# A change to a kernel

A Trainium2 kernel in raw Bass for eight cores. Each change is traced through the code before it is run; then its result is given, and at the end why.

## The inputs

From the reference program:

~~~python
D_MODEL = 1024
BATCH = 1
SEQ = 1024
DEPTH = 1
CHUNK = 64
LEFT_CHUNKS = 8
BAND_CHUNKS = LEFT_CHUNKS + 1
BAND = BAND_CHUNKS * CHUNK
MAX_REL = 128
N_REL = (CHUNK - 1) + MAX_REL + 1
CONV_WIDTH = D_MODEL // 2
CONV_KERNEL = 31
ATT_HEADS = 8
ATT_HEAD_DIM = 64
ATT_WIDTH = ATT_HEADS * ATT_HEAD_DIM
MEM_LEN = 256
MEM_HEADS = 4
MEM_HEAD_DIM = 128
MEM_WIDTH = MEM_HEADS * MEM_HEAD_DIM
N_BRANCHES = 3
D_FF = 2816
EPS = 1e-6
MASK_VALUE = -1e30
COL_CONV = 2 * CONV_WIDTH
COL_ATT = 3 * ATT_WIDTH
COL_MEM = MEM_WIDTH
COL_GATE = N_BRANCHES * D_MODEL
IN_COLS = COL_CONV + COL_ATT + COL_MEM + COL_GATE
kernel_name = "chunk_causal_hybrid_conformer_block"
_drawn_inputs = setup_inputs
def setup_inputs(seed: int = 0) -> dict:
    key = jax.random.key(seed)
    ks = jax.random.split(key, 24)
    L = DEPTH
    def nrm(k, shape, scale):
        return jax.random.normal(k, shape, jnp.float32) * scale
    def gain(k, shape):
        return 1.0 + nrm(k, shape, 0.05)
    return {
        "x": nrm(ks[0], (BATCH, SEQ, D_MODEL), 1.0),
        "mem": nrm(ks[1], (BATCH, MEM_LEN, D_MODEL), 1.0),
        "ffn1_norm": gain(ks[2], (L, D_MODEL)),
        "ffn1_w_up": nrm(ks[3], (L, D_MODEL, 2 * D_FF), D_MODEL ** -0.5),
        "ffn1_w_down": nrm(ks[4], (L, D_FF, D_MODEL), D_FF ** -0.5),
        "mix_norm": gain(ks[5], (L, D_MODEL)),
        "mem_norm": gain(ks[6], (L, D_MODEL)),
        "w_in": nrm(ks[7], (L, D_MODEL, IN_COLS), D_MODEL ** -0.5),
        "b_gate": nrm(ks[8], (L, N_BRANCHES * D_MODEL), 0.1),
        "conv_dw_w": nrm(ks[9], (L, CONV_KERNEL, CONV_WIDTH), CONV_KERNEL ** -0.5),
        "conv_dw_b": nrm(ks[10], (L, CONV_WIDTH), 0.02),
        "conv_ln_g": gain(ks[11], (L, CONV_WIDTH)),
        "conv_ln_b": nrm(ks[12], (L, CONV_WIDTH), 0.02),
        "conv_w_pw": nrm(ks[13], (L, CONV_WIDTH, D_MODEL), CONV_WIDTH ** -0.5),
        "att_rel_bias": nrm(ks[14], (L, ATT_HEADS, N_REL), 0.5),
        "att_w_o": nrm(ks[15], (L, ATT_WIDTH, D_MODEL), ATT_WIDTH ** -0.5),
        "mem_w_kv": nrm(ks[16], (L, D_MODEL, 2 * MEM_WIDTH), D_MODEL ** -0.5),
        "mem_w_o": nrm(ks[17], (L, MEM_WIDTH, D_MODEL), MEM_WIDTH ** -0.5),
        "w_out": nrm(ks[18], (L, D_MODEL, D_MODEL), D_MODEL ** -0.5),
        "ffn2_norm": gain(ks[19], (L, D_MODEL)),
        "ffn2_w_up": nrm(ks[20], (L, D_MODEL, 2 * D_FF), D_MODEL ** -0.5),
        "ffn2_w_down": nrm(ks[21], (L, D_FF, D_MODEL), D_FF ** -0.5),
        "final_norm": gain(ks[22], (D_MODEL,)),
    }
def setup_inputs(seed=0):
    import zlib
    import numpy as np
    out = dict(_drawn_inputs(seed))
    spreads = {}
    factors = {'mix_norm': 2.825,
     'mem_norm': 8.0,
     'b_gate': 4.669,
     'conv_dw_b': 15.666,
     'conv_ln_g': 10.698,
     'conv_ln_b': 29.339,
     'ffn2_norm': 3.012}
    for name, (base, spread) in spreads.items():
        noise = np.random.default_rng([zlib.crc32(name.encode()), seed]).standard_normal(out[name].shape)
        drawn = base * np.exp(spread * noise) if base else spread * noise
        out[name] = __import__('jax').numpy.asarray(drawn.astype(out[name].dtype))
    for name, factor in factors.items():
        out[name] = (out[name] * factor).astype(out[name].dtype)
    return out
~~~

## The kernel

This version passes the check below. Parts that the changes do not touch are left out, as marked.

~~~python
from contextlib import ExitStack
import concourse.bass as bass
from concourse import mybir
F32 = mybir.dt.float32
F32R = mybir.dt.float32r
ALU = mybir.AluOpType
ACT = mybir.ActivationFunctionType
AX = mybir.AxisListType
CORES = 8
P = 128
SEQ = 1024
OWN = SEQ // CORES
# ... lines 13 to 21 left out
CONV = 512
CT = CONV // P
# ... lines 24 to 26 left out
HEADS = 8
DH = 64
PAIRS = HEADS // 2
# ... lines 30 to 32 left out
MH = 4
# ... lines 34 to 36 left out
BANK = 512
# ... lines 38 to 44 left out
U_MV = U_MK + MH
U_CONV = U_MV + 4
U_Q = U_CONV + 2 * CT
U_MQ = U_Q + 4
U_K = U_MQ + 4
U_V = U_K + 4
U_GATE = U_V + 4
U_MIX = U_GATE + 24
U_OUT = U_MIX + 12
U_FFN2 = U_OUT + 8
UNITS = U_FFN2 + 6 * GROUPS
RAW = 8
CUT = 4
# ... lines 58 to 63 left out
WEIGHT_SUMS = (((1, 0), "add", (1, 1)), ((1, 1),), ((0, 0), "add", (0, 1)), ((0, 0),),
               ((0, 0), "add", (1, 1)), ((1, 0), "subtract", (0, 0)), ((0, 1), "subtract", (1, 1)))
ROW_SUMS = (((0, 0),), ((1, 0), "subtract", (0, 0)), ((1, 1),), ((0, 1), "subtract", (1, 1)),
# ... lines 67 to 90 left out
C_DWB = C_DW + CT * TAPS
C_LNG = C_DWB + CT
C_LNB = C_LNG + CT
N_PAR = C_LNB + CT
MEM_AT = tuple(range(2, 2 + KT))
MEM_ITEMS = MH // 2
ITEMS = MEM_ITEMS + HEADS
CONV_BRANCH, ATT_BRANCH, MEM_BRANCH = 0, 1, 2
MIX = tuple((b, c) for c in range(2) for b in (CONV_BRANCH, MEM_BRANCH, ATT_BRANCH))
GATE_BANK = (1, 2, 0, 1, 2, 0)
MIX_BANK = (1, 2, 0, 3, 4, 5)
# ... lines 102 to 119 left out
def lo_on_vector(u):
    return u >= U_Q
def raw_slot(u):
    if u < U_WIDE:
        return u % RAW, u - RAW if u >= RAW else None
    i = (u - U_WIDE) % (2 * RAW)
    return (RAW + i if i < RAW else (U_WIDE + i) % RAW), u - 2 * RAW if u >= U_WIDE + RAW else None
# ... lines 127 to 136 stand in the diff
    return (n, 0) if n < MEM_ITEMS else (MEM_ITEMS + (n - MEM_ITEMS) // 2, (n - MEM_ITEMS) % 2)
def ends_product(n):
    return n < MEM_ITEMS or (n - MEM_ITEMS) % 2 == 1
def program(nc, a, y_out):
    bias_rows = nc.dram_tensor("bias_rows", (HEADS, P, LOC), F32, kind="Internal").ap()
    with ExitStack() as ctx:
        def sem(name):
            return ctx.enter_context(nc.semaphore(name))
# ... lines 145 to 182 left out
        into = raw_region()
        into("f_raw", [P, F_RAW, UNIT])
        mem_tok = into("mem_tok", [P, MT, D])
        hi_region, lo_region = region(size([P, CUT, UNIT])), region(size([P, CUT, UNIT]))
        w_hi = hi_region()("w_hi", [P, CUT, UNIT], F32R)
        w_lo = lo_region()("w_lo", [P, CUT, UNIT], F32R)
        into = hi_region()
        f_hi, sums_a = into("f_hi", [P, F_CUT, PIECE], F32R), into("sums_a", [P, SUMS // 2, PIECE])
        into = lo_region()
# ... lines 192 to 195 left out
        mv_1 = fixed("mv_1", [P, BANK])
        h_region = region(2 * size([P, STRASSEN, KT // 2, HN]))
        into = h_region()
        s_hi = into("s_hi", [P, STRASSEN, KT // 2, HN], F32R)
        s_lo = into("s_lo", [P, STRASSEN, KT // 2, HN], F32R)
        into = h_region()
# ... lines 202 to 205 left out
        mk = into("mk", [P, MH, MEM])
        mv = (into("mv_0", [P, BANK]), mv_1)
        w_wide = h_region()("w_wide", [P, 2 * KT, LOC])
        x_region = region(size([P, KT, LOC]))
        into = x_region()
        x = into("x", [P, KT, LOC])
        into = x_region()
        q_tok, mq_tok = into("q_tok", [P, BANK]), into("mq_tok", [P, BANK])
        conv_in = into("conv_in", [P, CT, CROWS])
        qt, mqt = into("qt", [P, PAIRS, P]), into("mqt", [P, MH, P])
# ... lines 216 to 225 stand in the diff
        hid_hi, hid_lo, hid_whole = [], [], []
        for par in range(2):
            into = hid_regions[par]()
            hid_hi.append(into(f"hid_hi{par}", [P, 2, LOC], F32R))
            hid_lo.append(into(f"hid_lo{par}", [P, 2, LOC], F32R))
            into = hid_regions[par]()
            into(f"hid_beside{par}", [P, 2, LOC])
# ... lines 233 to 236 left out
        vals = hid_regions[0]()("vals", [P, LT, BANK])
        keys = hid_regions[1]()("keys", [P, PAIRS, LOC])
        into = hid_regions[1]()
        yt_hi, yt_lo = into("yt_hi", [P, KT, P], F32R), into("yt_lo", [P, KT, P], F32R)
        into = hid_regions[0]()
        y, y_part, h2 = into("y", [P, D]), into("y_part", [P, BANK]), into("h2", [P, D])
        junk = hid_regions[0]()("junk", [P, D])
        act_region = region(4 * size([P, LOC]))
        into = act_region()
        up_gate, up_value = into("up_gate", [P, 2, LOC]), into("up_value", [P, 2, LOC])
        into = act_region()
        sq_sum, std, rstd = into("sq_sum", [P, LOC]), into("std", [P, LOC]), into("rstd", [P, LOC])
        into = act_region()
        squared = [into(f"squared{i}", [P, KT // 2, HN]) for i in range(2)]
        diagonal = act_region()("diagonal", [P, LOC])
        into = act_region()
        bias, probs = into("bias", [P, 2, LOC]), into("probs", [P, 2, LOC])
        into = act_region()
        h2t_hi, h2t_lo = into("h2t_hi", [P, KT, P], F32R), into("h2t_lo", [P, KT, P], F32R)
        silu2 = into("silu2", [P, 2, 2 * P])
        memt_region = region(2 * size([P, KT, MEM]))
        into = memt_region()
        mem_hi, mem_lo = into("mem_hi", [P, KT, MEM], F32R), into("mem_lo", [P, KT, MEM], F32R)
        mem_sq = memt_region()("mem_sq", [P, MT, D])
# ... lines 261 to 267 stand in the diff
        hid2t_lo = into("hid2t_lo", [P, 2, 2, P], F32R)
        out = into("out", [P, D])
        ps = ctx.enter_context(nc.psum_tensor("ps", [P, 8 * BANK], F32))
        ps_banks = ps[:].rearrange("p (b c) -> p b c", b=8)
        def bank(b):
            return ps[:, b * BANK:(b + 1) * BANK]
        def halves(b):
            return ps_banks[:, b:b + 2, 0:HN]
        def split(t):
            return t.rearrange("p (i c) -> p i c", i=2)
        w_loaded = [sem(f"w_loaded{i}") for i in range(2 * RAW)]
        w_hi_done, w_lo_pool, w_lo_dve, w_used = sem("w_hi_done"), sem("w_lo_pool"), sem("w_lo_dve"), sem("w_used")
        const_ready, ident_ready, params_loaded = sem("const_ready"), sem("ident_ready"), sem("params_loaded")
        gain_loaded, direct_done, direct_out = sem("gain_loaded"), sem("direct_done"), sem("direct_out")
        x_loaded = {(k, r): sem(f"x_loaded{k}{r}") for k in range(2) for r in range(2)}
        f_sum_done, f_hi_done, f_lo_done, f_used = sem("f_sum_done"), sem("f_hi_done"), sem("f_lo_done"), sem("f_used")
        gained_done = {(k, r): sem(f"gained_done{k}{r}") for k in range(2) for r in range(2)}
        squared_done, squared_added = sem("squared_done"), sem("squared_added")
        gate_scaled, value_scaled = sem("gate_scaled"), sem("value_scaled")
        row_sum_done, s_hi_done, s_lo_pool, s_lo_dve = (
            sem("row_sum_done"), sem("s_hi_done"), sem("s_lo_pool"), sem("s_lo_dve"))
        mem_loaded, gates_loaded, mask_loaded, gains_loaded = (
            sem("mem_loaded"), sem("gates_loaded"), sem("mask_loaded"), sem("gains_loaded"))
        bias_loaded = [sem("bias_loaded0"), sem("bias_loaded1")]
        rows_stored, y_stored = sem("rows_stored"), sem("y_stored")
        sq_done, sum_done, total_done, std_done = sem("sq_done"), sem("sum_done"), sem("total_done"), sem("std_done")
        row_rcp_done, spread_done, rstd_spread = sem("row_rcp_done"), sem("spread_done"), sem("rstd_spread")
        rstd_done, scaled_done, h_hi_done, h_lo_done = (
            sem("rstd_done"), sem("scaled_done"), sem("h_hi_done"), sem("h_lo_done"))
        first_done, add_done = sem("first_done"), sem("add_done")
        silu_done, prod_done, hid_hi_done, hid_lo_done = (
            sem("silu_done"), sem("prod_done"), sem("hid_hi_done"), sem("hid_lo_done"))
        hid_lo_first = sem("hid_lo_first")
        down_done, acc_done = sem("down_done"), sem("acc_done")
        mem_sq_done, mem_std_done, mem_rstd_done, mem_scaled = (
            sem("mem_sq_done"), sem("mem_std_done"), sem("mem_rstd_done"), sem("mem_scaled"))
        mem_hi_done, mem_lo_done = sem("mem_hi_done"), sem("mem_lo_done")
        mk_out, mv_out, k_out, v_out = sem("mk_out"), sem("mv_out"), sem("k_out"), sem("v_out")
        x_turned, x_tok_done = sem("x_turned"), sem("x_tok_done")
        glu_sig_done, conv_in_done, tap_done, conv_turned = (
            sem("glu_sig_done"), sem("conv_in_done"), sem("tap_done"), sem("conv_turned"))
        ln_sum_done, ln_mean_done, ln_sq_done, ln_std_done = (
# ... lines 310 to 320 stand in the diff
        res_done, res_sq_done, res_sum_done, res_std_done, res_rstd_done = (
            sem("res_done"), sem("res_sq_done"), sem("res_sum_done"), sem("res_std_done"), sem("res_rstd_done"))
        h2_done, h2_turned, h2t_hi_done, h2t_lo_done = (
            sem("h2_done"), sem("h2_turned"), sem("h2t_hi_done"), sem("h2t_lo_done"))
        silu2_done, prod2_done, hid2_turned, hid2t_hi_done, hid2t_lo_done = (
            sem("silu2_done"), sem("prod2_done"), sem("hid2_turned"), sem("hid2t_hi_done"), sem("hid2t_lo_done"))
        gained_out, out_done, out_done_act = sem("gained_out"), sem("out_done"), sem("out_done_act")
        def in_two(t):
            return t.rearrange("p (i c) -> p i c", i=2)
        def raw(u):
            i = raw_slot(u)[0]
            return in_two(w_raw[:, i, :]) if i < RAW else w_wide[:, 2 * (i - RAW):2 * (i - RAW) + 2, 0:PIECE]
        def lo_wait(engine, u):
            engine.wait_ge(w_lo_dve if lo_on_vector(u) else w_lo_pool, lo_count(u))
        def cut_lo(engine, ops, u, done):
            engine.wait_ge(w_hi_done, sum(map(is_cut, range(u + 1))))
            ops.tensor_tensor(in_two(w_lo[:, u % CUT, :]), raw(u), in_two(w_hi[:, u % CUT, :].bitcast(F32)),
                              ALU.subtract).then_inc(done, 1)
# ... lines 339 to 343 left out
        def f_raw_wait(engine, f):
            engine.wait_ge(w_loaded[f % F_RAW], 16 * (f // F_RAW + 1))
# ... lines 346 to 374 left out
        def cut_rows(ops, engine, m, chunk, done):
            engine.wait_ge(s_hi_done, 2 * ROW_ORDER.index(m) + chunk + 1)
            s = slice(2 * chunk, 2 * chunk + 2)
            ops.tensor_tensor(s_lo[:, m, s, :], whole_rows(m, chunk), s_hi[:, m, s, :].bitcast(F32),
                              ALU.subtract).then_inc(done, 1)
        def cut_piece(pool, p):
            pool.wait_ge(f_hi_done, p + 1)
            nc.gpsimd.tensor_tensor(f_lo[:, f_slot(p), :], whole_piece(p)[0], f_hi[:, f_slot(p), :].bitcast(F32),
                                    ALU.subtract).then_inc(f_lo_done, 1)
        def hidden(g, t):
            return hid_whole[g % 2][:, t, :]
        def hidden_lo(ops, engine, g, t, done):
            engine.wait_ge(hid_hi_done, 2 * g + (1 - t) + 1)
            ops.tensor_tensor(hid_lo[g % 2][:, t, :], hidden(g, t), hid_hi[g % 2][:, t, :].bitcast(F32),
                              ALU.subtract).then_inc(done, 1)
        block = ctx.enter_context(nc.Block())
        @block.sync
        def _(sp):
            def load_rows(k, r):
                cols = slice(r * HN, (r + 1) * HN)
                tiles = slice(k * KT // 2, (k + 1) * KT // 2)
# ... lines 396 to 411 left out
            for f in range(F_UNITS):
# ... lines 413 to 416 left out
                sp.dma_start(w_raw[:, f % F_RAW, :], a["weights"][f]).then_inc(w_loaded[f % F_RAW], 16)
            for u in range(UNITS):
                if U_WIDE <= u < U_MIX + 2 * RAW:
                    sp.wait_ge(w_used, U_GATE + (u - U_WIDE) * 3 // 4)
                slot, before = raw_slot(u)
                if before is not None and is_cut(before):
                    lo_wait(sp, before)
# ... lines 424 to 429 left out
                sp.dma_start(raw(u), in_two(a["weights"][F_UNITS + u])).then_inc(w_loaded[slot], 16)
            sp.wait_ge(out_done, 1)
            sp.dma_start(y_out[:, 0:BANK], out[:, 0:BANK]).then_inc(y_stored, 16)
# ... lines 433 to 465 left out
        def _(pe):
            def step(dst, stationary, moving, start, stop):
                (sh, sl), (mh, ml) = stationary, moving
                nc.tensor.matmul(dst, sh, mh, start=start, stop=False)
                nc.tensor.matmul(dst, sh, ml, start=False, stop=False)
                return nc.tensor.matmul(dst, sl, mh, start=False, stop=stop)
            def both(hi, lo, *at):
                return hi[at], lo[at]
            ALL = slice(None)
            def weight(u, at_col, width):
                s = (ALL, u % CUT, slice(at_col, at_col + width))
                return both(w_hi, w_lo, *s)
            def rows(k, half):
                return both(h_hi, h_lo, ALL, k, slice(half * HN, (half + 1) * HN))
# ... lines 480 to 487 left out
            def spread_factors():
                pe.wait_ge(spread_done, 1)
                for r in range(LT):
                    to = 6 * BANK + r * P
# ... lines 492 to 514 left out
            def up(g, j):
# ... lines 516 to 525 left out
                for k in range(KT // 2):
                    if g == 1 and k % 2 == 0:
                        row_lo_wait(pe, m, k // 2)
                    mm = step(bank(j % 4)[:, 0:HN], both(f_hi, f_lo, ALL, f_slot(p), slice(k * P, (k + 1) * P)),
                              both(s_hi, s_lo, ALL, m, k), k == 0, k == KT // 2 - 1)
# ... lines 531 to 534 left out
            def down(g, d):
# ... lines 536 to 557 left out
                for k in range(2):
                    slot = f_slot(piece_down(g, d // 4, k))
                    for half in range(2):
                        a_hid = both(hid_hi[g % 2], hid_lo[g % 2], ALL, k, slice(half * HN, (half + 1) * HN))
                        mm = step(pair((d + 2) % 4, half),
                                  both(f_hi, f_lo, ALL, slot, slice(d % 4 * P, (d % 4 + 1) * P)),
# ... lines 564 to 580 left out
            for t in range(MH):
                u = U_MK + t
                lo_wait(pe, u)
                pe.wait_ge(acc_done, KT * (GROUPS - 1) + 6 + t // 2 + 1)
                for k in range(KT):
                    mm = step(bank(t)[:, 0:MEM], weight(u, k * P, P), both(mem_hi, mem_lo, ALL, k), k == 0, k == KT - 1)
# ... lines 587 to 590 left out
            for j in range(4):
                u = U_MV + j
                lo_wait(pe, u)
                for i in range(2):
                    k = 2 * j + i
                    for m in range(MT):
                        mm = step(bank(6 + m), both(mem_hi, mem_lo, ALL, k, slice(m * P, (m + 1) * P)),
                                  weight(u, i * BANK, BANK), k == 0, k == KT - 1)
                mm.then_inc(w_used, 1)
            for t in range(CT):
                pe.wait_ge(mk_out, t + 1)
                for i in range(2):
                    u = U_CONV + 2 * t + i
                    pe.wait_ge(w_loaded[raw_slot(u)[0]], 16 * raw_count(u))
                    for k in range(KT):
                        if t == 0 and i == 0:
                            pe.wait_ge(scaled_done, k + 1)
                        mm = nc.tensor.matmul(bank(t)[:, i * GATE_AT:i * GATE_AT + CROWS],
                                              w_raw[:, raw_slot(u)[0], k * P:(k + 1) * P], scaled[1][:, k, HN - CROWS:HN],
# ... lines 610 to 618 left out
            def own(k):
                return both(h_hi, h_lo, ALL, k, slice(BACK, LOC))
            def project(b, u, j):
                lo_wait(pe, u)
                for i in range(2):
                    k = 2 * j + i
                    mm = step(bank(b), own(k), weight(u, i * BANK, BANK), k == 0, k == KT - 1)
# ... lines 626 to 632 left out
            for j in range(4):
                project(4, U_Q + j, j)
# ... lines 635 to 638 left out
            for t in range(PAIRS):
                u = U_K + t
                lo_wait(pe, u)
# ... lines 642 to 645 left out
                for k in range(KT):
                    for half in range(2):
                        mm = step(pair(t % 2, half), weight(u, k * P, P), rows(k, half), k == 0, k == KT - 1)
# ... lines 649 to 652 left out
            for j in range(4):
                u = U_V + j
                lo_wait(pe, u)
                for i in range(2):
                    k = 2 * j + i
                    for r in range(LT):
                        if k == 0 and r == LT - 1:
                            pe.wait_ge(k_out, 3)
                        mm = step(bank(V_BANK[r]), both(h_hi, h_lo, ALL, k, slice(r * P, (r + 1) * P)),
                                  weight(u, i * BANK, BANK), k == 0, k == KT - 1)
                mm.then_inc(w_used, 1)
                if j == 0:
                    pe.wait_ge(tap_done, CT * TAPS)
                    for t in range(CT):
                        mm = nc.tensor.transpose(bank(1)[:, t * P:(t + 1) * P], conv[:, t, :], ident[:])
                    mm.then_inc(conv_turned, 1)
                if j == 2:
                    pe.wait_ge(ln_done, 1)
                    pe.wait_ge(k_out, PAIRS)
                    for t in range(CT):
# ... lines 673 to 675 left out
            def gate(n):
                p, j = n // 4, n % 4
                if j == 0:
                    if p == 1:
                        pe.wait_ge(ct_done, CT)
# ... lines 681 to 687 left out
            def scores(n):
                if n == 0:
                    pe.wait_ge(v_out, 1)
                elif n <= MEM_ITEMS:
# ... lines 692 to 694 left out
                if n < MEM_ITEMS:
# ... lines 696 to 699 left out
                else:
                    h = n - MEM_ITEMS
                    r, t = slice(DH * (h % 2), DH * (h % 2 + 1)), h // 2
# ... lines 703 to 706 left out
            def turn_probs(n):
# ... lines 708 to 712 left out
                for i in range(2 * MT if n < MEM_ITEMS else LT):
                    to = 5 * BANK + i * P
                    mm = nc.tensor.transpose(ps[:, to:to + P], probs[:, n % 2, i * P:(i + 1) * P], ident[:])
                mm.then_inc(p_turned, 1)
            def values(n):
                m, _ = probs_of(n)
                at_col = m % 2 * 2 * P
                pe.wait_ge(pt_out, n + 1)
# ... lines 721 to 727 stand in the diff
                        for s in range(MT):
                            mm = nc.tensor.matmul(bank(7)[:, at_col + e * P:at_col + (e + 1) * P],
                                                  mv[s][:, h * P:(h + 1) * P], pt[m % 2][:, e, s * P:(s + 1) * P],
                                                  start=s == 0, stop=s == MT - 1)
                else:
                    t = m - MEM_ITEMS
                    for s in range(LT):
                        mm = nc.tensor.matmul(bank(7)[:, at_col:at_col + 2 * P], vals[:, s, t * P:(t + 1) * P],
# ... lines 736 to 750 stand in the diff
                    scores(n)
                for i in range(2):
                    if 2 + 2 * n + i < 4 * len(MIX):
                        gate(2 + 2 * n + i)
                if n >= 1:
# ... lines 756 to 767 stand in the diff
            def turn_y(c):
                pe.wait_ge(y_done, 3 * c + 3)
                for i in range(4):
                    k = 4 * c + i
                    mm = nc.tensor.transpose(bank(6 + c)[:, i * P:(i + 1) * P], y[:, k * P:(k + 1) * P], ident[:])
                mm.then_inc(y_turned, 1)
            turn_y(0)
# ... lines 775 to 781 left out
            for n, (c, j) in enumerate(OUT_ORDER):
# ... lines 783 to 790 left out
                u = U_OUT + n
                lo_wait(pe, u)
                for i in range(2):
                    k = 2 * j + i
                    mm = step(bank(c), both(yt_hi, yt_lo, ALL, k), weight(u, i * BANK, BANK), k == 0, k == KT - 1)
                mm.then_inc(w_used, 1)
            def up2(g, js):
                for j in js:
# ... lines 799 to 803 left out
                    lo_wait(pe, u)
                    for i in range(2):
                        k = 2 * j + i
                        mm = step(bank(2 + g % 2), both(h2t_hi, h2t_lo, ALL, k), weight(u, i * BANK, BANK),
# ... lines 808 to 817 left out
            def down2(g):
                pe.wait_ge(hid2t_lo_done, g + 1)
                for c in range(2):
# ... lines 821 to 823 left out
                    lo_wait(pe, u)
                    for i in range(2):
                        mm = step(bank(c), both(hid2t_hi, hid2t_lo, ALL, g % 2, i), weight(u, i * BANK, BANK),
# ... lines 827 to 839 left out
        def _(act):
            cut_to = [0]
            def split_hi(n):
                for u in filter(is_cut, range(cut_to[0], min(n, UNITS))):
                    act.wait_ge(w_loaded[raw_slot(u)[0]], 16 * raw_count(u))
                    if u >= CUT:
                        act.wait_ge(w_used, cut_before(u) + 1)
                    else:
                        act.wait_ge(f_used, min(len(ALL_PIECES) - F_CUT + 2 * (u + 1), len(ALL_PIECES)))
                    nc.scalar.activation(in_two(w_hi[:, u % CUT, :]), raw(u), ACT.Copy).then_inc(w_hi_done, 1)
                cut_to[0] = max(cut_to[0], n)
            def after(u):
                split_hi(u + CUT)
                act.wait_ge(w_used, u + 1)
            def copy(dst, src, done, scale=1.0):
                nc.scalar.activation(dst, src, ACT.Copy, scale=scale).then_inc(done, 1)
            def first_squares(k, r):
# ... lines 857 to 859 left out
                tiles, cols = slice(k * KT // 2, (k + 1) * KT // 2), slice(r * HN, (r + 1) * HN)
# ... lines 861 to 870 left out
            def deviation():
                act.wait_ge(total_done, 2)
                nc.scalar.activation(split(std[:]), halves(4), ACT.Sqrt, bias=eps[:],
                                     scale=1.0 / D).then_inc(std_done, 1)
            def round_rows(i):
                half, k = 1 - i // KT, i % KT
                act.wait_ge(scaled_done, i + 1)
                copy(h_hi[:, k, half * HN:(half + 1) * HN], scaled[half][:, k, :], h_hi_done)
            def load_table(function):
                nc.scalar.activation(spare[:], eps[:], function)
            gain = slice(C_FFN1, C_FFN1 + KT)
# ... lines 882 to 885 left out
            def round_pieces(n):
                for p in range(pieces_cut[0], min(n, len(ALL_PIECES))):
# ... lines 888 to 894 left out
                    copy(f_hi[:, f_slot(p), :], src, f_hi_done)
                pieces_cut[0] = max(pieces_cut[0], min(n, len(ALL_PIECES)))
            def begin_results(g, j):
# ... lines 898 to 900 left out
                for tile, half, sign in FIRST[j // 2]:
                    e = nc.scalar.activation(result(j % 2, tile, half), bank(j % 4)[:, 0:HN], ACT.Copy,
                                             scale=sign)
                e.then_inc(first_done, 1)
            def round_rows_1(m):
                for chunk in range(2):
# ... lines 907 to 910 left out
                    copy(s_hi[:, m, 2 * chunk:2 * chunk + 2, :], whole_rows(m, chunk), s_hi_done)
# ... lines 912 to 925 left out
            copy(rstd1[:], ps[:, 6 * BANK:6 * BANK + LOC], rstd_done)
# ... lines 927 to 947 left out
            def round_hidden_1(g, t):
                act.wait_ge(prod_done, 2 * g + (1 - t) + 1)
                copy(hid_hi[g % 2][:, t, :], hidden(g, t), hid_hi_done)
# ... lines 951 to 975 left out
            split_hi(U_MK + 1)
# ... lines 977 to 982 left out
            for k in range(KT):
                act.wait_ge(acc_done, KT * (GROUPS - 1) + k + 1)
                squares(k)
                if k == 3:
                    split_hi(U_MK + 2)
            split_hi(U_MK + CUT)
            deviation()
            split_hi(U_MK + 1 + CUT)
            def keep_memory_keys(t):
                act.wait_ge(w_used, U_MK + t + 1)
                copy(mk[:, t, :], bank(t)[:, 0:MEM], mk_out)
            for i in range(2 * KT):
                round_rows(i)
                if i % 2 == 1:
                    split_hi(U_MK + i // 2 + 2 + CUT)
                    if 1 <= i // 2 <= MH:
                        keep_memory_keys(i // 2 - 1)
            after(U_MV + 3)
            for m in range(MT):
                copy(mv[m][:], bank(6 + m), mv_out)
            def load_bias(h):
                if h >= 2:
                    act.wait_ge(max_done, MEM_ITEMS + h - 1)
# ... lines 1006 to 1010 left out
            for t in range(CT):
                after(U_CONV + 2 * t + 1)
# ... lines 1013 to 1018 left out
            def turned_queries(n, dst):
                act.wait_ge(q_turned, n + 1)
                copy(dst[:].rearrange("p t c -> p (t c)"), bank(6 + n), qt_out)
            after(U_Q + 3)
            copy(q_tok[:], bank(4), q_out, scale=DH ** -0.5)
            after(U_MQ + 3)
            copy(mq_tok[:], bank(5), q_out, scale=P ** -0.5)
            turned_queries(0, qt)
            for t in range(PAIRS):
                after(U_K + t)
                copy(split(keys[:, t, :]), halves(2 * (t % 2)), k_out)
# ... lines 1030 to 1034 left out
            nc.scalar.activation(conv_tok[:], bank(1), ACT.Copy, accum_out=lcol[:, 0:1]).then_inc(ln_sum_done, 1)
            act.wait_ge(ln_mean_done, 1)
            nc.scalar.activation(ct[:].rearrange("p t c -> p (t c)"), bank(1), ACT.Square, bias=lcol[:, 1:2],
                                 accum_out=lcol[:, 2:3]).then_inc(ln_sq_done, 1)
            act.wait_ge(ln_sq_done, 1)
            nc.scalar.activation(lcol[:, 3:4], lcol[:, 2:3], ACT.Sqrt, bias=eps[:],
                                 scale=1.0 / CONV).then_inc(ln_std_done, 1)
            load_table(ACT.Silu)
            after(U_V + 2)
            act.wait_ge(ln_turned, 1)
            for t in range(CT):
                nc.scalar.activation(ct[:, t, :], bank(2)[:, t * P:(t + 1) * P], ACT.Silu,
# ... lines 1047 to 1053 stand in the diff
            def exps(n):
                c = 2 * (n % 2)
                act.wait_ge(max_done, n + 1)
                if n < MEM_ITEMS:
                    for e in range(2):
                        i = nc.scalar.activation(probs[:, n % 2, e * MEM:(e + 1) * MEM],
                                                 bank(3)[:, e * MEM:(e + 1) * MEM], ACT.Exp,
# ... lines 1061 to 1066 left out
            def probs_out(n):
                m, e = probs_of(n)
                act.wait_ge(p_turned, n + 1)
                if m >= 2:
                    act.wait_ge(pv_done, m - 1)
                if n < MEM_ITEMS:
                    copy(pt[m % 2][:, :, 0:MEM], split(bank(5)), pt_out)
                else:
                    copy(pt[m % 2][:, e, :], ps[:, 5 * BANK:5 * BANK + LOC], pt_out)
            def round_out(m):
# ... lines 1077 to 1087 stand in the diff
                    if MEM_ITEMS <= n < HEADS:
                        load_bias(n)
                split_hi(min(U_GATE + 2 + 2 * n + 1, U_MIX - 1) + CUT)
                if n >= 1:
                    probs_out(n - 1)
                if n >= 2 and ends_product(n - 2):
                    round_out(probs_of(n - 2)[0])
            def gate_cols(i):
                b, c = MIX[i]
# ... lines 1097 to 1112 stand in the diff
            def own_square(n, c):
                act.wait_ge(res_done, 2 * n + c + 1)
                s = slice(c * BANK, (c + 1) * BANK)
                nc.scalar.activation(junk[:, s], x_tok[:, s], ACT.Square,
                                     accum_out=xcol[:, n, c:c + 1]).then_inc(res_sq_done, 1)
            def own_deviation(n):
                act.wait_ge(res_sum_done, n + 1)
# ... lines 1120 to 1122 left out
            def round_own(c):
                act.wait_ge(h2_turned, c + 1)
                copy(h2t_hi[:, 4 * c:4 * c + 4, :].rearrange("p k c -> p (k c)"), bank(4 + c), h2t_hi_done)
            split_hi(U_OUT + 5 + CUT)
            load_table(ACT.Sqrt)
            split_hi(U_OUT + 6 + CUT)
            round_own(0)
            own_square(0, 0)
            split_hi(U_OUT + 8 + CUT)
            round_own(1)
            split_hi(U_FFN2 + 1 + CUT)
            own_square(0, 1)
            own_deviation(0)
            split_hi(U_FFN2 + 2 + CUT)
            load_table(ACT.Silu)
            def round_hidden(g):
# ... lines 1139 to 1141 left out
                copy(hid2t_hi[:, g % 2, :, :].rearrange("p i c -> p (i c)"), bank(6 + g % 2)[:, 0:2 * P],
                     hid2t_hi_done)
            for g in range(GROUPS):
                if g >= 1:
                    split_hi(up_unit(U_FFN2, g, 1) + CUT)
# ... lines 1147 to 1155 left out
            split_hi(UNITS - 1)
            round_hidden(GROUPS - 1)
            split_hi(UNITS)
# ... lines 1159 to 1163 left out
            s = slice(BANK, 2 * BANK)
            copy(out[:, s], out[:, s], out_done_act, scale=xcol[:, 1, 4:5])
# ... lines 1166 to 1168 left out
        def _(dve):
            cut_to = [0]
            def split_lo(n):
                for u in range(cut_to[0], min(n, UNITS)):
                    if is_cut(u) and lo_on_vector(u):
                        cut_lo(dve, nc.vector, u, w_lo_dve)
                cut_to[0] = max(cut_to[0], n)
            def cut(dst, whole, hi, done):
                nc.vector.tensor_tensor(dst, whole, hi.bitcast(F32), ALU.subtract).then_inc(done, 1)
# ... lines 1178 to 1185 left out
            def normalise():
                for half in (1, 0):
                    s = slice(half * HN, (half + 1) * HN)
# ... lines 1189 to 1193 left out
                    for k in range(KT + 1):
# ... lines 1195 to 1199 left out
                        if k > 0:
                            dve.wait_ge(h_hi_done, i)
                            cut(h_lo[:, k - 1, s], scaled[half][:, k - 1, :], h_hi[:, k - 1, s], h_lo_done)
            sums_made = [0]
            def make_sums(n):
                for p in range(sums_made[0], min(n, len(ALL_PIECES))):
# ... lines 1206 to 1217 left out
                    nc.vector.tensor_tensor(sum_of(q), b0, b1,
                                            ALU.add if op == "add" else ALU.subtract).then_inc(f_sum_done, 1)
                sums_made[0] = max(sums_made[0], min(n, len(ALL_PIECES)))
            def sum_rows(m):
# ... lines 1222 to 1227 left out
                for c in range(2):
                    s = slice(2 * c, 2 * c + 2)
                    nc.vector.tensor_tensor(row_sums[:, i % 3, s, :], gained_block(*first)[:, s, :],
                                            gained_block(*second)[:, s, :],
                                            ALU.add if op == "add" else ALU.subtract).then_inc(row_sum_done, 1)
            def add_results(g, j):
                m, part = j // 2, j % 2
                dve.wait_ge(f_used, piece_up(g, j) + 1)
                for e, block_at in enumerate(ADDED[m]):
# ... lines 1237 to 1243 left out
                    nc.vector.tensor_tensor(c, c, bank(j % 4)[:, 0:HN],
                                            ALU.subtract if m in SUBTRACTED else ALU.add).then_inc(add_done, 1)
# ... lines 1246 to 1302 left out
            def cut_memory(k):
                dve.wait_ge(mem_hi_done, k + 1)
                nc.vector.scalar_tensor_tensor(
# ... lines 1306 to 1308 left out
                    op0=ALU.mult, op1=ALU.subtract).then_inc(mem_lo_done, 1)
            def add_down(g, d):
# ... lines 1311 to 1313 left out
                nc.vector.scalar_tensor_tensor(out=split(x[:, d, :]), in0=halves(2 * ((d + 2) % 4)), scalar=0.5,
                                               in1=split(x[:, d, :]), op0=ALU.mult, op1=ALU.add).then_inc(acc_done, 1)
# ... lines 1316 to 1367 left out
            for c in range(2):
                dve.wait_ge(x_turned, c + 1)
                nc.vector.tensor_copy(x_tok[:, c * BANK:(c + 1) * BANK], bank(6 + c)).then_inc(x_tok_done, 1)
            taps_of = [[] for _ in range(CT)]
            def taps(count, tiles):
                while count and any(len(n) < TAPS for n in taps_of[:tiles]):
# ... lines 1374 to 1389 left out
            for t in range(CT):
                if t == CT - 1:
                    split_lo(U_Q + 2)
# ... lines 1393 to 1395 left out
                if t == CT - 1:
                    split_lo(U_Q + CUT)
                else:
                    taps((10, 16, 10)[t], t + 1)
            for u in range(U_Q, U_K):
                split_lo(u + 1 + CUT)
                taps(3, CT)
            for u in range(U_K, U_V):
                taps(16, CT)
                split_lo(u + 1 + CUT)
            taps(CT * TAPS, CT)
            dve.wait_ge(ln_sum_done, 1)
            nc.vector.tensor_scalar(lcol[:, 1:2], lcol[:, 0:1], -1.0 / CONV, None, ALU.mult).then_inc(ln_mean_done, 1)
            dve.wait_ge(ln_std_done, 1)
            nc.vector.reciprocal(lcol[:, 4:5], lcol[:, 3:4]).then_inc(ln_rstd_done, 1)
# ... lines 1411 to 1418 stand in the diff
                if r == 2:
                    split_lo(U_GATE + CUT)
                nc.vector.tensor_copy(vals[:, r, :], bank(V_BANK[r])).then_inc(v_out, 1)
            def maxima(n):
                c = 2 * (n % 2)
                dve.wait_ge(qk_done, n + 1)
                if n < MEM_ITEMS:
                    nc.vector.tensor_reduce(stat[:, 0, c:c + 2], split(bank(3)), AX.X, ALU.max,
                                            negate=True).then_inc(max_done, 1)
                else:
                    h = n - MEM_ITEMS
                    dve.wait_ge(bias_masked, h + 1)
                    dve.wait_ge(p_turned, n - 1)
                    nc.vector.tensor_tensor_reduce(split(probs[:, n % 2, :]), halves(3), split(bias[:, h % 2, :]), -1.0,
                                                   BIG, ALU.add, ALU.min, stat[:, 0, c:c + 1]).then_inc(max_done, 1)
            def normalise_probs(n):
                c = 2 * (n % 2)
                w = 2 if n < MEM_ITEMS else 1
                dve.wait_ge(exp_done, n + 1)
                nc.vector.reciprocal(stat[:, 2, c:c + w], stat[:, 1, c:c + w]).then_inc(rcp_done, 1)
                dve.wait_ge(rcp_done, n + 1)
                for e in range(w):
# ... lines 1441 to 1456 stand in the diff
            def logits(i):
                dve.wait_ge(w_used, U_GATE + 4 * i + 4)
                if i == 0:
                    dve.wait_ge(gates_loaded, 16)
                s = gates[:, gate_cols(i)]
                nc.vector.tensor_tensor(s, bank(GATE_BANK[i]), s, ALU.add).then_inc(logits_done, 1)
            for n in range(ITEMS + 1):
                if n < ITEMS:
                    maxima(n)
                split_lo(min(U_GATE + 2 + 2 * n + 1, U_MIX - 1) + CUT)
                if n < ITEMS:
# ... lines 1468 to 1475 stand in the diff
                sig, src = gates[:, gate_cols(i)], bank(MIX_BANK[i])
                dve.wait_ge(w_used, U_MIX + 2 * i + 2)
                dve.wait_ge(sig_done, i + 1)
                if i % 3 == 0:
                    nc.vector.tensor_tensor(y[:, s], sig, src, ALU.mult).then_inc(y_done, 1)
                else:
                    dve.wait_ge(y_done, i)
                    nc.vector.tensor_tensor(y_part[:], sig, src, ALU.mult).then_inc(y_part_done, 1)
                    dve.wait_ge(y_part_done, i - i // 3)
                    nc.vector.tensor_tensor(y[:, s], y[:, s], y_part[:], ALU.add).then_inc(y_done, 1)
            def cut_y(c):
                dve.wait_ge(yt_hi_done, c + 1)
# ... lines 1488 to 1499 stand in the diff
            def add_out(c):
                s = slice(c * BANK, (c + 1) * BANK)
                dve.wait_ge(w_used, U_OUT + 6 + 2 * c)
                nc.vector.tensor_tensor(x_tok[:, s], x_tok[:, s], bank(c), ALU.add).then_inc(res_done, 1)
                dve.wait_ge(res_done, c + 1)
                if c == 0:
                    dve.wait_ge(gains_loaded, 32)
                nc.vector.tensor_tensor(h2[:, s], x_tok[:, s], g_ffn2[:, s], ALU.mult).then_inc(h2_done, 1)
            def cut_own(c):
                s = slice(4 * c, 4 * c + 4)
                dve.wait_ge(h2t_hi_done, c + 1)
                cut(h2t_lo[:, s, :].rearrange("p k c -> p (k c)"), bank(4 + c),
# ... lines 1512 to 1520 left out
            split_lo(U_OUT + 5 + CUT)
# ... lines 1522 to 1524 left out
            split_lo(U_OUT + 7 + CUT)
            own_partial(0)
            cut_own(1)
            split_lo(U_FFN2 + CUT)
            own_factor(0)
            split_lo(U_FFN2 + 1 + CUT)
            def cut_hidden(g):
                dve.wait_ge(hid2t_hi_done, g + 1)
                cut(hid2t_lo[:, g % 2, :, :].rearrange("p i c -> p (i c)"), bank(6 + g % 2)[:, 0:2 * P],
                    hid2t_hi[:, g % 2, :, :].rearrange("p i c -> p (i c)"), hid2t_lo_done)
            for g in range(GROUPS):
                if g >= 1:
                    split_lo(up_unit(U_FFN2, g, 1) + CUT)
                    cut_hidden(g - 1)
                split_lo(up_unit(U_FFN2, g, 3) + CUT)
# ... lines 1540 to 1545 left out
            split_lo(UNITS - 1)
            cut_hidden(GROUPS - 1)
            split_lo(UNITS)
            for c in range(2):
                s = slice(c * BANK, (c + 1) * BANK)
# ... lines 1551 to 1558 left out
            nc.vector.tensor_scalar(out[:, 0:BANK], out[:, 0:BANK], xcol[:, 1, 4:5], None, ALU.mult).then_inc(out_done, 1)
def stream(inputs):
    import numpy as np
    def cut(w, rows, width):
        w = np.asarray(w)
        r, c = w.shape
        b = w.reshape(r // rows, rows // P, P, c // width, width)
        return b.transpose(0, 3, 2, 1, 4).reshape(r // rows, c // width, P, rows // P * width)
    def stationary(w):
        return list(cut(w, D, P)[0])
    def moving(w):
        b = cut(w, 2 * P, BANK)
# ... lines 1571 to 1577 left out
    a0, m0 = 2 * CONV, 2 * CONV + 3 * HEADS * DH
    g0 = m0 + MH * P
    width = HEADS * DH
    def ffn(up, down, units_of_up):
        gate, value = np.split(up[0], 2, axis=1)
        down = cut(down[0], 2 * P, BANK)
        return interleave([units_of_up(gate[:, s], value[:, s]) for s in
                           (slice(2 * P * g, 2 * P * (g + 1)) for g in range(GROUPS))], list(down))
    def tiles(gate, value):
        return [t for pair in zip(stationary(gate)[::-1], stationary(value)[::-1]) for t in pair]
    mem_keys, mem_values = np.split(inputs["mem_w_kv"][0], 2, axis=1)
# ... lines 1589 to 1594 left out
    for b, c in MIX:
        units += moving(w_in[:, g0 + b * D + c * BANK:g0 + b * D + (c + 1) * BANK])
    branches = {b: inputs[n][0] for b, n in ((CONV_BRANCH, "conv_w_pw"), (MEM_BRANCH, "mem_w_o"), (ATT_BRANCH, "att_w_o"))}
    for b, c in MIX:
        units += moving(branches[b][:, c * BANK:(c + 1) * BANK])
# ... lines 1600 to 1605 left out
def kernel(**inputs):
# ... lines 1607 to 1612 left out
    params = np.concatenate(
        [columns(inputs[n].reshape(-1)) for n in ("ffn1_norm", "mix_norm", "mem_norm")]
        + [inputs["conv_dw_w"][0].reshape(TAPS, CT, P).transpose(2, 1, 0).reshape(P, CT * TAPS)]
# ... lines 1616 to 1632 left out
    for core in range(CORES):
# ... lines 1634 to 1650 left out
~~~

## The check

Each version is built for the chip and then run in the instruction-level simulator with its race detector on. The run must end, and the outputs must be finite and agree with the reference within bounds. A version can fail by a data race, a semaphore race, a deadlock, NaN or inf, wrong values, a read of memory that it has not written, or a refusal by the build. The simulator fills memory that was never written with NaN and refuses most reads of bytes that still belong to an earlier tile.

## Change 1, to the kernel above

~~~diff
--- before.py
+++ after.py
@@ -127,10 +127,14 @@
 def raw_count(u):
     return ((F_UNITS // F_RAW if raw_slot(u)[0] < F_RAW else 0)
             + sum(raw_slot(v)[0] == raw_slot(u)[0] for v in range(u + 1)))
+PLAIN = ((U_CONV, U_Q), (U_MIX, U_OUT))
 def is_cut(u):
-    return not U_CONV <= u < U_Q
+    return not any(start <= u < end for start, end in PLAIN)
 def cut_before(u):
-    return u - CUT - (U_Q - U_CONV) if U_Q <= u < U_Q + CUT else u - CUT
+    for start, end in PLAIN:
+        if end <= u < end + CUT:
+            return u - CUT - (end - start)
+    return u - CUT
 def lo_count(u):
     return sum(is_cut(v) and lo_on_vector(v) == lo_on_vector(u) for v in range(u + 1))
 def probs_of(n):
@@ -216,10 +220,9 @@
         glu_sig = into("glu_sig", [P, 2, CROWS])
         conv = into("conv", [P, CT, P])
         conv_tok = into("conv_tok", [P, CONV])
-        om_hi, om_lo = into("om_hi", [P, MH, P], F32R), into("om_lo", [P, MH, P], F32R)
+        om = into("om", [P, MH, P])
         into = x_region()
         ct = into("ct", [P, CT, P])
-        ct_hi, ct_lo = into("ct_hi", [P, CT, P], F32R), into("ct_lo", [P, CT, P], F32R)
         both_hid_at = at[0]
         hid_regions = [region(4 * size([P, LOC])) for _ in range(2)]
         assert at[0] - both_hid_at == size([P, KT, LOC])
@@ -261,7 +264,7 @@
         row_sums = memt_region()("row_sums", [P, 3, KT // 2, HN])
         into = memt_region()
         pt = [into(f"pt{i}", [P, 2, LOC]) for i in range(2)]
-        o_hi, o_lo = into("o_hi", [P, PAIRS, P], F32R), into("o_lo", [P, PAIRS, P], F32R)
+        o = into("o", [P, PAIRS, P])
         into = memt_region()
         hid2 = into("hid2", [P, 2, 2 * P])
         hid2t_hi = into("hid2t_hi", [P, 2, 2, P], F32R)
@@ -310,11 +313,10 @@
             sem("ln_sum_done"), sem("ln_mean_done"), sem("ln_sq_done"), sem("ln_std_done"))
         ln_rstd_done, ln_done, ln_turned, ct_done = (
             sem("ln_rstd_done"), sem("ln_done"), sem("ln_turned"), sem("ct_done"))
-        ct_hi_done, ct_lo_done = sem("ct_hi_done"), sem("ct_lo_done")
         q_out, q_turned, qt_out = sem("q_out"), sem("q_turned"), sem("qt_out")
         bias_masked, qk_done, max_done, exp_done = sem("bias_masked"), sem("qk_done"), sem("max_done"), sem("exp_done")
         rcp_done, norm_done, p_turned, pt_out = sem("rcp_done"), sem("norm_done"), sem("p_turned"), sem("pt_out")
-        pv_done, o_hi_done, o_lo_done = sem("pv_done"), sem("o_hi_done"), sem("o_lo_done")
+        pv_done, o_done = sem("pv_done"), sem("o_done")
         logits_done, sig_done, y_part_done, y_done = (
             sem("logits_done"), sem("sig_done"), sem("y_part_done"), sem("y_done"))
         y_turned, yt_hi_done, yt_lo_done = sem("y_turned"), sem("yt_hi_done"), sem("yt_lo_done")
@@ -721,7 +723,7 @@
                 if m == 0:
                     pe.wait_ge(v_out, 4)
                 else:
-                    pe.wait_ge(o_lo_done, m)
+                    pe.wait_ge(o_done, m)
                 if n < MEM_ITEMS:
                     for e in range(2):
                         h = 2 * n + e
@@ -736,15 +738,15 @@
                                               pt[m % 2][:, :, s * P:(s + 1) * P], start=s == 0, stop=s == LT - 1)
                 mm.then_inc(pv_done, 1)
             def branch(i):
-                operand = {CONV_BRANCH: (ct_hi, ct_lo), MEM_BRANCH: (om_hi, om_lo), ATT_BRANCH: (o_hi, o_lo)}[MIX[i][0]]
+                operand = {CONV_BRANCH: ct, MEM_BRANCH: om, ATT_BRANCH: o}[MIX[i][0]]
                 if i < 3:
                     pe.wait_ge(logits_done, 4 + i)
                 for j in range(2):
                     u = U_MIX + 2 * i + j
-                    lo_wait(pe, u)
+                    pe.wait_ge(w_loaded[raw_slot(u)[0]], 16 * raw_count(u))
                     for k in range(2):
-                        mm = step(bank(MIX_BANK[i]), both(*operand, ALL, 2 * j + k), weight(u, k * BANK, BANK),
-                                  j == 0 and k == 0, j == 1 and k == 1)
+                        mm = nc.tensor.matmul(bank(MIX_BANK[i]), operand[:, 2 * j + k, :], raw(u)[:, k, :],
+                                              start=j == 0 and k == 0, stop=j == 1 and k == 1)
                     mm.then_inc(w_used, 1)
             for n in range(ITEMS + 1):
                 if n < ITEMS:
@@ -756,12 +758,11 @@
                     turn_probs(n - 1)
                 if n >= 2 and ends_product(n - 2):
                     values(n - 2)
-            pe.wait_ge(ct_lo_done, 1)
             branch(0)
             values(ITEMS - 1)
-            pe.wait_ge(o_lo_done, MEM_ITEMS)
+            pe.wait_ge(o_done, MEM_ITEMS)
             branch(1)
-            pe.wait_ge(o_lo_done, MEM_ITEMS + PAIRS)
+            pe.wait_ge(o_done, MEM_ITEMS + PAIRS)
             branch(2)
             branch(3)
             branch(4)
@@ -1047,7 +1048,6 @@
                                      scale=params[:, C_LNG + t:C_LNG + t + 1],
                                      bias=params[:, C_LNB + t:C_LNB + t + 1]).then_inc(ct_done, 1)
             act.wait_ge(ct_done, CT)
-            copy(ct_hi[:], ct[:], ct_hi_done)
             load_table(ACT.Exp)
             after(U_V + 3)
             split_hi(U_GATE + 2 + CUT)
@@ -1077,11 +1077,11 @@
                 act.wait_ge(pv_done, m + 1)
                 b = bank(7)[:, m % 2 * 2 * P:(m % 2 + 1) * 2 * P]
                 if m < MEM_ITEMS:
-                    copy(om_hi[:, 2 * m:2 * m + 2, :], split(b), o_hi_done)
+                    copy(om[:, 2 * m:2 * m + 2, :], split(b), o_done)
                 else:
                     t = m - MEM_ITEMS
-                    nc.scalar.activation(o_hi[0:DH, t, :], b[0:DH, 0:P], ACT.Copy)
-                    copy(o_hi[DH:P, t, :], b[DH:P, P:2 * P], o_hi_done)
+                    nc.scalar.activation(o[0:DH, t, :], b[0:DH, 0:P], ACT.Copy)
+                    copy(o[DH:P, t, :], b[DH:P, P:2 * P], o_done)
             for n in range(ITEMS + 1):
                 if n < ITEMS:
                     exps(n)
@@ -1097,16 +1097,13 @@
                 return slice(b * D + c * BANK, b * D + (c + 1) * BANK)
             for i in range(len(MIX)):
                 if i == 2:
-                    split_hi(U_MIX + 2 + CUT)
                     round_out(probs_of(ITEMS - 1)[0])
-                if i >= 2:
-                    split_hi(U_MIX + i + 1 + CUT)
+                split_hi(U_OUT + i - 1)
                 act.wait_ge(logits_done, i + 1)
                 nc.scalar.activation(gates[:, gate_cols(i)], gates[:, gate_cols(i)], ACT.Sigmoid).then_inc(sig_done, 1)
             def round_y(c):
                 act.wait_ge(y_turned, c + 1)
                 copy(yt_hi[:, 4 * c:4 * c + 4, :].rearrange("p k c -> p (k c)"), bank(6 + c), yt_hi_done)
-            split_hi(U_MIX + 9 + CUT)
             round_y(0)
             split_hi(U_OUT + 2 + CUT)
             round_y(1)
@@ -1411,8 +1408,6 @@
             dve.wait_ge(ln_rstd_done, 1)
             nc.vector.tensor_scalar(conv_tok[:], conv_tok[:], lcol[:, 1:2], lcol[:, 4:5], ALU.add,
                                     ALU.mult).then_inc(ln_done, 1)
-            dve.wait_ge(ct_hi_done, 1)
-            cut(ct_lo[:], ct[:], ct_hi[:], ct_lo_done)
             split_lo(U_GATE + 2)
             dve.wait_ge(w_used, U_V + 4)
             for r in range(LT):
@@ -1441,16 +1436,6 @@
                     s = probs[:, n % 2, e * MEM:(e + 1) * MEM] if n < MEM_ITEMS else probs[:, n % 2, :]
                     i = nc.vector.tensor_scalar(s, s, stat[:, 2, c + e:c + e + 1], None, ALU.mult)
                 i.then_inc(norm_done, 1)
-            def cut_out(m):
-                dve.wait_ge(o_hi_done, m + 1)
-                b = bank(7)[:, m % 2 * 2 * P:(m % 2 + 1) * 2 * P]
-                if m < MEM_ITEMS:
-                    cut(om_lo[:, 2 * m:2 * m + 2, :], split(b), om_hi[:, 2 * m:2 * m + 2, :], o_lo_done)
-                else:
-                    t = m - MEM_ITEMS
-                    for r, s in ((slice(0, DH), slice(0, P)), (slice(DH, P), slice(P, 2 * P))):
-                        i = nc.vector.tensor_tensor(o_lo[r, t, :], b[r, s], o_hi[r, t, :].bitcast(F32), ALU.subtract)
-                    i.then_inc(o_lo_done, 1)
             def gate_cols(i):
                 b, c = MIX[i]
                 return slice(b * D + c * BANK, b * D + (c + 1) * BANK)
@@ -1468,8 +1453,6 @@
                     normalise_probs(n)
                 if n % 2 == 0 and n >= 2:
                     logits(n // 2 - 1)
-                if n >= 2 and ends_product(n - 2):
-                    cut_out(probs_of(n - 2)[0])
             logits(len(MIX) - 1)
             def mix(i):
                 s = slice(MIX[i][1] * BANK, (MIX[i][1] + 1) * BANK)
@@ -1488,12 +1471,11 @@
                 s = slice(4 * c, 4 * c + 4)
                 cut(yt_lo[:, s, :].rearrange("p k c -> p (k c)"), bank(6 + c),
                     yt_hi[:, s, :].rearrange("p k c -> p (k c)"), yt_lo_done)
-            split_lo(U_MIX + 1 + CUT)
-            cut_out(probs_of(ITEMS - 1)[0])
+            dve.wait_ge(pv_done, MEM_ITEMS + PAIRS)
             for i in range(len(MIX)):
                 if i == 5:
                     cut_y(0)
-                split_lo(U_MIX + 2 * i + 1 + CUT)
+                split_lo(U_OUT + i - 1)
                 mix(i)
             split_lo(U_OUT + 1 + CUT)
             cut_y(1)
~~~

### Trace

1. Hunks in order, with no judgement yet.
- `PLAIN`, `is_cut`, `cut_before`: units `U_MIX..U_OUT-1` join `U_CONV..U_Q-1` as uncut. `lo_count` and the `w_hi_done` targets change with them from `U_OUT` on.
- Allocations: `om` and `o` replace hi/lo pairs; `ct_hi` and `ct_lo` go.
- Semaphores: `ct_hi_done`, `ct_lo_done`, `o_hi_done` and `o_lo_done` go; `o_done` comes.
- `values`: waits on `o_done`, bank 7.
- `branch`: single matmuls on `raw(u)`, waiting on `w_loaded`.
- PE tail: the `ct_lo_done` wait is gone; `o_done` gates branches 1 and 2.
- ACT: `round_out` writes `om`/`o`; the `split_hi` schedule becomes `U_OUT + i - 1`.
- DVE: the `ct` cut and `cut_out` are removed; a `pv_done` wait is added; `split_lo(U_OUT + i - 1)`.

2. Unit numbers. The start of the unit list is left out. The differences are printed: 8 conv units, 4 each of Q, MQ, K and V, 24 gates, 12 mix units, 8 out units. With `U_MK` = 0, which the `u < CUT` branch of `split_hi` suggests, `U_CONV`=8, `U_Q`=16, `U_GATE`=32, `U_MIX`=56, `U_OUT`=68, `U_FFN2`=76.

3. Does a cut slot keep its right predecessor? For u=68, `cut_before` gives 68-4-12=52, and both have slot 0 modulo 4. For u=71 it gives 55, slot 3. For u=72 the range `end <= u < end + CUT` is left and the answer is 68. For u=16 it gives 4. `U_MIX` units never reach the function, because `split_hi` filters by `is_cut`. ACT waits `w_used` >= 53 before writing slot 0 for unit 68, and PE increments `w_used` once per unit in unit order. `cut_lo` waits `w_hi_done`, so the lo slot inherits that wait. Producers and consumers both compute their counts from `is_cut`.

4. Are the new operands legal? `raw(u)` is a [P, 2, 512] fp32 view of `w_raw` or `w_wide`, and `raw(u)[:, k, :]` is the same 512 columns that `weight(u, k * BANK, BANK)` copied from. Output is [128, 512] fp32, one bank. `operand[:, 2 * j + k, :]` runs over 0, 1, 2, 3, inside CT, MH and PAIRS, all 4. Stationary and moving are both in SBUF and fp32. `start` is set only at j=0,k=0 and `stop` only at j=1,k=1. Each branch has its own bank from `MIX_BANK`, so no group clears another's written bits.

5. Is the weight in memory when PE reads it? `pe.wait_ge(w_loaded[raw_slot(u)[0]], 16 * raw_count(u))` asks for the full 16 of that load and its predecessors in the slot. The next load of the slot is u+16: for unit 56 it is unit 72. The printed loader has `if before is not None and is_cut(before): lo_wait(sp, before)`, and for 56 `is_cut` is now false. Lines 424 to 429, where an uncut predecessor must be handled, are left out. Conv units 8 to 15 already need that case, since PE reads their slots directly before loads 16 to 23. The hidden condition cannot be read, so this stays a residual risk, for both bytes and semaphore.

6. `ct` is now read by PE in branches 0 and 3. Who orders ACT's Silu writes before it? The `ct_lo_done` wait is gone, but `gate(n)` with p=1, j=0 has `pe.wait_ge(ct_done, CT)`. That gate, n=4, is issued at loop trip 1, long before `branch(0)`. Four Silu activations each increment `ct_done`, and CT is 4, so all are complete.

7. Do other tenants overwrite `ct` before branch 3? It sits at the start of `x_region`, on the bytes of `x` and of `q_tok`. `q_tok` is written before the Silu stage and not again in printed lines. The other tenants follow in the q_tok list: `mq_tok`, `conv_in`, `qt` and onward. Their second 2 KiB and beyond no longer meet `ct`. `om` takes the first half of the old pair's bytes, so it also does not move onto a neighbour. `o` likewise follows `pt`: `hid2`, its turned pair and `out` take 512+512+512+1024 floats, which with LOC=640 is the two `pt` tiles exactly.

8. Attention output. ACT writes `om` once per memory item, and `o` in two activations with the increment on the second. ScalarE's queue is strict FIFO, and completion of the second covers the first. `branch(1)` waits `o_done` 2, `branch(2)` waits 6. MIX order is conv, mem, att, so the matching operands are used. `round_out` runs for m=0,1,2,3,4 at trips 2, 3, 5, 7, 9 and m=5 at i=2, giving 6.

9. Bank 7. PE's `values` for m waits `o_done` >= m, so ACT has finished reading products 0 to m-1 before PE writes the bank, as the Trainium skill's PSUM page requires per bank and quadrant. ACT waits `pv_done` m+1 before reading. DVE no longer touches the bank until `cut_y(1)`, behind `yt_hi_done`.

10. Waits that left with `cut_out`. `y` and `y_part` lie in `hid_regions[0]` on `vals`. `mix(0)` waits only `w_used` U_MIX+2, which `branch(0)` meets before `values(ITEMS - 1)` reads `vals`. Could `mix(0)` overwrite them? The new `dve.wait_ge(pv_done, MEM_ITEMS + PAIRS)` asks for 6; products end at n=0,1,3,5,7,9, six increments. The overwrite is held back.

11. Removing the `ct_hi_done` wait on DVE lets the `vals` copies start earlier. They still follow `w_used` U_V+4. ACT may then be reading bank 2; is that in `V_BANK`? The constant is left out, but PE writes transposes into banks 1 and 2 in the middle of the V groups, so neither can hold an open V group.

12. Deadlock, by hand. PE: `branch(0)` needs `logits_done` 4; DVE issues `logits(5)` before its `pv_done` wait. `values(9)` needs `pt_out` 10 from ACT's trip 10 and `o_done` 5, from trip 9. ACT at i=0 and i=1 calls `split_hi(67)` and `split_hi(68)`, which cut nothing; at i=2 it rounds first, then `split_hi(69)` waits for load 68. That load's pace is `U_GATE + (u - U_WIDE) * 3 // 4`; with `U_WIDE` no lower than `U_GATE` it is at most 59, met at the latest inside branch 1, which needs nothing later from ACT. At i=5 ACT cuts 71, pace at most 61, met at the latest inside branch 2, whose `o_done` 6 came at i=2.

13. DVE tail. At i=2 it cuts lo 68 after ACT's hi; at i=5 `cut_y(0)` waits `yt_hi_done` 1. ACT reaches `round_y(0)` after its loop, `turn_y(0)` needs `y_done` 3 from mixes 0 to 2. No cycle. ACT's next `split_hi(U_OUT + 6)` reaches unit 73 and needs `w_used` 70, that is out units 68 and 69. Their lo parts were made at i=2 and i=3, and their yt half at i=5. Those units' order within `OUT_ORDER` is left out.

14. Weighing. No printed line gives a fault. Numerically, full fp32 products replace a three-term split. The riskiest new access is PE reading `raw(u)` of mix units while loads 72 to 83 reuse those slots; its arrival side is closed by the `w_loaded` wait, and its release side rests on the unseen uncut-predecessor branch that conv units already need. The `ct` read is closed by `pe.wait_ge(ct_done, CT)`, and the `vals` overwrite by the `pv_done` wait. The forecast is a pass, with a data race on the raw slots as the main alternative.

Verdict before the run: it passes the check (chance of passing: 82 in 100).

### Result

The version passed the check. It also gave the right result on a Trainium2 chip.

## Why change 1 passed

A near version failed with a data race:

~~~text
RaceCondition: Single-core race (core 0)
WRITE(y_109) without proper synchronization with prior op READ(vals_105) which is PE instruction #3672, but this WRITE is only synchronized with PE instructions through #3671.
Prior Instruction I-5401 :  PE Matmult wait:S[o_done]>=5 out=[dt.float32@ps_set+3840:[[4096, 128], [1, 256]]] in=[dt.float32@pt1_131_set:[[1280, 128], [640, 2], [1, 128]], dt.float32@vals_105_set+384:[[2560, 128], [1, 128]]] start_tensor_calc=True stop_tensor_calc=False tile_size=(128, 128) tile_position=(0, 0) 
[cut]
~~~

From that version to this one:

~~~diff
--- before.py
+++ after.py
@@ -1472,4 +1472,5 @@
                 cut(yt_lo[:, s, :].rearrange("p k c -> p (k c)"), bank(6 + c),
                     yt_hi[:, s, :].rearrange("p k c -> p (k c)"), yt_lo_done)
+            dve.wait_ge(pv_done, MEM_ITEMS + PAIRS)
             for i in range(len(MIX)):
                 if i == 5:
~~~

The easiest place to break is the hand-over of `hid_regions[0]` from `vals` to `y`. The old `cut_out(probs_of(ITEMS - 1)[0])` waited for `o_hi_done` at 6, and ACT raised that only after `pv_done` 6. DVE therefore could not enter the mix loop before the last value product. The change deletes that call. `mix(0)` waits for `w_used` U_MIX + 2 and `sig_done` 1, and both can be met before PE finishes `values(ITEMS - 1)`, which PE issues after `branch(0)`.

The new `dve.wait_ge(pv_done, MEM_ITEMS + PAIRS)` asks for 2 + 4 = 6. The six products end at n = 0, 1, 3, 5, 7 and 9, so the sixth increment comes from that last product.

The near version differs only by lacking this line. Its message names a write of `y_109` against a read of `vals_105`. The Matmult waits for `o_done` 5, writes PSUM column 3840 (bank 7 plus 256) and reads `vals` at 384, which is m = 5, t = 3, s = 0. The write is ordered only through PE #3671, likely the last matmul of `branch(0)`; #3672 is this read. The write is the multiply in `mix(0)`: it fills the first 512 columns of `y`, which cover 384 to 511, and every later write of `y` waits for `w_used` U_MIX + 4 or more, which PE raises only after this product.

The deciding rule comes from code and message: bytes that another engine reads may be rewritten only behind a wait that covers their last reader. The near version on a chip: not run.

The trace in hindsight. The forecast was right. Step 10 decided it: it found the removed wait, the overlap of `y` with `vals`, and the new count of 6. The near version's message confirms it.

Step 10 has one false phrase: "`mix(0)` waits only `w_used` U_MIX+2". The code also has `dve.wait_ge(sig_done, i + 1)`, so `sig_done` 1 is needed. That wait does not cover `values(ITEMS - 1)` either, so the finding stands.

Step 5 left the release of raw slots to left-out lines, step 11 inferred `V_BANK`, and step 13 left `OUT_ORDER` open. Step 2 guessed `U_MK` = 0 and step 12 guessed `U_WIDE`. The passing run shows no race or deadlock from the first three; it does not prove the guessed numbers.

To carry over. When a removed step also carried a wait, list every later write on that engine that the wait held back, and check that a remaining or new wait counts up to the last reader of the reused bytes.
